# A change to a kernel

A Trainium2 kernel in Tile for eight cores. Each change is traced through the code before it is run; then its result is given, and at the end why.

## The inputs

From the reference program:

~~~python
D_MODEL = 1024
BATCH = 1
SEQ = 1024
DEPTH = 1
CHUNK = 64
N_META = 16
EPS = 1e-6
NEG = -1e30
ML_HEADS = 4
ML_DQK = 128
ML_DV = 256
ML_CONV = 4
GATE_CAP = 15.0
RT_HEADS = 4
RT_DQK = 128
RT_DV = 256
ROPE_BASE = 10000.0
D_MIX = ML_HEADS * ML_DV + RT_HEADS * RT_DV
COLUMN_SIZES = (
    ML_HEADS * ML_DQK,
    ML_HEADS * ML_DQK,
    ML_HEADS * ML_DV,
    ML_HEADS * ML_DV,
    ML_HEADS,
    ML_HEADS,
    RT_HEADS * RT_DQK,
    RT_HEADS * RT_DQK,
    RT_HEADS * RT_DV,
    RT_HEADS * RT_DV,
)
D_IN = sum(COLUMN_SIZES)
D_FF = 2816
FFN_CONV = 3
kernel_name = "hymba_mlstm_retention_convffn"
_drawn_inputs = setup_float32
def setup_float32(seed: int = 0) -> dict:
    key = jax.random.key(0)
    ks = jax.random.split(key, 20)
    f32 = jnp.float32
    nrm = lambda k, s, sc: jax.random.normal(k, s, f32) * sc
    return {
        "x": nrm(ks[0], (BATCH, SEQ, D_MODEL), 1.0),
        "meta_tokens": nrm(ks[1], (N_META, D_MODEL), 1.0),
        "norm_mix_g": 1.0 + nrm(ks[2], (DEPTH, D_MODEL), 0.02),
        "w_in": nrm(ks[3], (DEPTH, D_MODEL, D_IN), D_MODEL ** -0.5),
        "ml_conv_w": nrm(ks[4], (DEPTH, ML_CONV, 2 * ML_HEADS * ML_DQK), ML_CONV ** -0.5),
        "ml_b_i": nrm(ks[5], (DEPTH, ML_HEADS), 0.1),
        "ml_b_f": jnp.linspace(3.0, 6.0, ML_HEADS, dtype=f32)[None, :] + nrm(ks[6], (DEPTH, ML_HEADS), 0.1),
        "ml_norm_g": 1.0 + nrm(ks[7], (DEPTH, ML_HEADS * ML_DV), 0.02),
        "rt_norm_g": 1.0 + nrm(ks[8], (DEPTH, RT_HEADS * RT_DV), 0.02),
        "w_out": nrm(ks[9], (DEPTH, D_MIX, D_MODEL), D_MIX ** -0.5),
        "norm_ffn_g": 1.0 + nrm(ks[10], (DEPTH, D_MODEL), 0.02),
        "w_up": nrm(ks[11], (DEPTH, D_MODEL, D_FF), D_MODEL ** -0.5),
        "w_gate": nrm(ks[12], (DEPTH, D_MODEL, D_FF), D_MODEL ** -0.5),
        "ffn_conv_w": nrm(ks[13], (DEPTH, FFN_CONV, D_FF), FFN_CONV ** -0.5),
        "w_down": nrm(ks[14], (DEPTH, D_FF, D_MODEL), D_FF ** -0.5),
        "norm_final_g": 1.0 + nrm(ks[15], (D_MODEL,), 0.02),
    }
def setup_float32(seed=0):
    import zlib
    import numpy as np
    out = dict(_drawn_inputs(seed))
    spreads = {}
    factors = {'ml_b_i': 64.0,
     'ml_norm_g': 81.505,
     'rt_norm_g': 77.357,
     'norm_ffn_g': 12.533,
     'norm_final_g': 23.495}
    for name, (base, spread) in spreads.items():
        noise = np.random.default_rng([zlib.crc32(name.encode()), seed]).standard_normal(out[name].shape)
        drawn = base * np.exp(spread * noise) if base else spread * noise
        out[name] = __import__('jax').numpy.asarray(drawn.astype(out[name].dtype))
    for name, factor in factors.items():
        out[name] = (out[name] * factor).astype(out[name].dtype)
    return out
def setup_inputs():
    return {k: jnp.asarray(v).astype(jnp.bfloat16) for k, v in setup_float32(0).items()}
~~~

## The kernel

This version passes the check below. Parts that the changes do not touch are left out, as marked.

~~~python
import numpy as np
import ml_dtypes
import concourse.bass as bass
import concourse.tile as tile
from concourse import mybir
BF = mybir.dt.bfloat16
F32 = mybir.dt.float32
ACT = mybir.ActivationFunctionType
OP = mybir.AluOpType
AX = mybir.AxisListType
ALL = ("core_a", "core_b", "hbm")
GROUPS = [list(range(8))]
NEG = -1e30
EPS = 1e-6
T = 1040
def input_shard_spec():
    return {
        "w_up": (None, None, ALL),
        "w_gate": (None, None, ALL),
        "ffn_conv_w": (None, None, ALL),
    }
PC = {}
# ... lines 23 to 35 left out
        def put(k, v):
            a, b = PC[k]
            tab[c, :, a:b] = v
# ... lines 39 to 58 left out
def _rope():
    d = 128
    inv = (10000.0 ** (-np.arange(0, d, 2, dtype=np.float64) / d))
    pos = np.arange(T) + 48.0
    ang = pos[None, :] * inv[:, None]
    tab = np.zeros((2, 128, 2, T), np.float32)
    tab[0, :, 0, :] = 0.5
    tab[1, :, 0, :] = np.concatenate([np.cos(ang)] * 2, 0)
    tab[1, :, 1, :] = np.concatenate([np.sin(ang)] * 2, 0)
    return tab.astype(ml_dtypes.bfloat16)
def _cbf():
    ident = np.eye(128)
    P = np.zeros((128, 128))
# ... lines 72 to 75 left out
    E = np.zeros((128, 9, 128))
# ... lines 77 to 81 left out
def _cf32():
    tri = (np.arange(128)[:, None] <= np.arange(128)[None, :]).astype(np.float32)
    return np.concatenate([tri, np.eye(128), np.ones((128, 128))], 1).astype(np.float32)
def kernel(tc, ins, outs):
    nc = tc.nc
    out = outs[0]
    V, S, G, PE, SY = nc.vector, nc.scalar, nc.gpsimd, nc.tensor, nc.sync
    MM = PE.matmul
    pctab = _percore()
    d_pc = nc.inline_tensor(pctab, name="c_pc")
    d_rope = nc.inline_tensor(_rope(), name="c_rope")
    d_cb = nc.inline_tensor(_cbf(), name="c_bf")
    d_cf = nc.inline_tensor(_cf32(), name="c_f32")
    NPC = pctab.shape[2]
    pid = nc.partition_id()
    isrt = pid // 4
    head = pid % 4
    offqk = head * 128 + isrt * 3080
    offvo = head * 256 + isrt * 3080
# ... lines 101 to 103 left out
    with contextlib.ExitStack() as es:
        cp = es.enter_context(tc.sbuf_pool(name="const", bufs=1))
        ep_cm = tc.sbuf_pool(name="early", bufs=1)
        ep = ep_cm.__enter__()
        wk_cm = tc.sbuf_pool(name="worke", bufs=2)
        wk = wk_cm.__enter__()
# ... lines 110 to 113 left out
        misc = pgp.tile([128, 512], F32, name="misc")
        mpos = [0]
        def mcol(n):
            a = mpos[0]
            mpos[0] += n
            assert mpos[0] <= 512
            return misc[:, a:a + n]
        def ptp(shape, dt=BF):
            return pst.tile(shape, dt, name="tp", tag="tp")
        def pab(shape):
            return pat.tile(shape, BF, name="atb", tag="at")
        def pm(shape):
            return pmm.tile(shape, F32, name="mm", tag="mm")
        def pa(shape):
            return pat.tile(shape, F32, name="at", tag="at")
        xp_cm = tc.sbuf_pool(name="xp", bufs=1, side="right")
        xp = xp_cm.__enter__()
        xm = xp.tile([16, 1024], BF, name="xm")
        xb = [xp.tile([128, 1024], BF, name=f"xb{i}") for i in range(8)]
        wvo = ep.tile([128, 8, 512], BF, name="wvo")
        wqk = ep.tile([128, 8, 256], BF, name="wqk")
        wg = ep.tile([128, 8, 8], BF, name="wg")
        g1 = cp.tile([128, 8], BF, name="g1")
        cb = cp.tile([128, 1664], BF, name="cb")
        cf = cp.tile([128, 384], F32, name="cf")
        pc = cp.tile([128, NPC], F32, name="pc")
        rope = ep.tile([128, 2, T], BF, name="rope")
        vecs = cp.tile([64, 128], BF, name="vecs")
        b8 = cp.tile([128, 8], BF, name="b8")
        V.memset(vecs[:], 0.0)
        wr = w_in[0].rearrange("(k p) n -> p k n", p=128)
        cw = ins["ml_conv_w"]
        fcw = ins["ffn_conv_w"]
        S.dma_start(out=cb[:, 0:128], in_=d_cb[:, 0:128])
        SY.dma_start(out=xb[0][:], in_=x[0, 0:128, :])
        SY.dma_start(out=xb[1][:], in_=x[0, 128:256, :])
        S.dma_start(out=xm[:], in_=ins["meta_tokens"][:, :])
        SY.dma_start(out=xb[2][:], in_=x[0, 256:384, :])
        SY.dma_start(out=xb[3][:], in_=x[0, 384:512, :])
        SY.dma_start(out=g1[:], in_=ins["norm_mix_g"][0].rearrange("(k p) -> p k", p=128))
        SY.dma_start(out=wg[:], in_=wr[:, :, 3072:3080])
        SY.dma_start(out=pc[:], in_=d_pc[bass.ds(pid, 1), :, :].rearrange("a p n -> (a p) n"))
        SY.dma_start(out=xb[4][:], in_=x[0, 512:640, :])
        SY.dma_start(out=wvo[:, :, 0:256], in_=wr[:, :, bass.ds(offvo + 1024, 256)])
        for i in range(5, 8):
            SY.dma_start(out=xb[i][:], in_=x[0, i * 128:(i + 1) * 128, :])
        G.dma_start(out=b8[:, 0:4], in_=ins["ml_b_i"][0:1, :].broadcast_to([128, 4]))
        G.dma_start(out=b8[:, 4:8], in_=ins["ml_b_f"][0:1, :].broadcast_to([128, 4]))
        SY.dma_start(out=vecs[0:4, :], in_=cw[0][:, bass.ds(head * 128, 128)])
        SY.dma_start(out=vecs[4:8, :], in_=cw[0][:, bass.ds(head * 128 + 512, 128)])
        SY.dma_start(out=vecs[16:24, :], in_=ins["norm_ffn_g"][0].rearrange("(k p) -> k p", p=128))
        SY.dma_start(out=vecs[24:32, :], in_=ins["norm_final_g"][:].rearrange("(k p) -> k p", p=128))
        SY.dma_start(out=wqk[:, :, 0:128], in_=wr[:, :, bass.ds(offqk, 128)])
        SY.dma_start(out=wqk[:, :, 128:256], in_=wr[:, :, bass.ds(offqk + 512, 128)])
        SY.dma_start(out=cf[:], in_=d_cf[:, :])
        SY.dma_start(out=vecs[32:34, :], in_=ins["ml_norm_g"][0][bass.ds(head * 256, 256)].rearrange("(k p) -> k p", p=128))
        SY.dma_start(out=vecs[34:36, :], in_=ins["rt_norm_g"][0][bass.ds(head * 256, 256)].rearrange("(k p) -> k p", p=128))
        SY.dma_start(out=vecs[36:42, :], in_=fcw[0][:, 0:256].rearrange("t (m p) -> t m p", p=128))
        SY.dma_start(out=vecs[42:45, 0:96], in_=fcw[0][:, 256:352])
        SY.dma_start(out=cb[:, 128:1664], in_=d_cb[:, 128:1664])
        SY.dma_start(out=wvo[:, :, 256:512], in_=wr[:, :, bass.ds(offvo + 2048, 256)])
        SY.dma_start(out=rope[:], in_=d_rope[bass.ds(isrt, 1), :, :, :].rearrange("a p s t -> (a p) s t"))
        own = [cp.tile([66, 1024], BF, name=f"own{i}") for i in range(2)]
        for hf in range(2):
            SY.dma_start(out=own[hf][0:64, :], in_=x[0][bass.ds(pid * 64 + hf * 512, 64), :])
        SY.dma_start(out=own[0][64:66, :], in_=ins["meta_tokens"][14:16, :])
        wo = cp.tile([128, 16, 1024], BF, name="wo")
        wor = ins["w_out"][0].rearrange("(t p) n -> p t n", p=128)
        for i in range(4):
            SY.dma_start(out=wo[:, i * 4:(i + 1) * 4, :], in_=wor[:, i * 4:(i + 1) * 4, :])
        wu = cp.tile([128, 8, 704], BF, name="wu")
        SY.dma_start(out=wu[:, :, 0:352], in_=ins["w_up"][0].rearrange("(k p) n -> p k n", p=128))
        SY.dma_start(out=wu[:, :, 352:704], in_=ins["w_gate"][0].rearrange("(k p) n -> p k n", p=128))
        wd = cp.tile([128, 8, 3, 1024], BF, name="wd")
        wdr = ins["w_down"][0].rearrange("(c f) n -> f c n", c=8)
        for t in range(3):
            r = 128 if t < 2 else 96
            SY.dma_start(out=wd[0:r, 0:4, t, :], in_=wdr[t * 128:t * 128 + r, 0:4, :])
            SY.dma_start(out=wd[0:r, 4:8, t, :], in_=wdr[t * 128:t * 128 + r, 4:8, :])
        ident = cb[:, 0:128]
        Pm = cb[:, 128:256]
        maskb = cb[:, 256:384]
        onesb = cb[:, 384:512]
        Eh = cb[:, 512:1664].rearrange("p (c n) -> p c n", c=9)
        tri = cf[:, 0:128]
        identf = cf[:, 128:256]
        onesf = cf[:, 256:384]
        def pcc(k):
            a, b = PC[k]
            return pc[:, a:b]
        nhalf = cp.tile([128, 8], F32, name="nhalf")
        V.memset(nhalf[:], -0.5)
        lowc = cp.tile([9, 128], F32, name="lowc")
        V.memset(lowc[:], -3e38)
        lne = cp.tile([128, 2], F32, name="lne")
        V.memset(lne[:, 0:1], float(np.log(1e-6)))
        V.memset(lne[:, 1:2], 1.0)
        wgs = ep.tile([128, 8, 2], BF, name="wgs")
        def fold_g():
            V.tensor_tensor(wg[:], wg[:], g1[:].unsqueeze(2).broadcast_to([128, 8, 8]), OP.mult)
            wgt = ep.tile([128, 8, 8], F32, name="wgt")
            V.tensor_tensor(wgt[:], wg[:], pcc("oh")[:, None, :].broadcast_to([128, 8, 8]), OP.mult)
            with nc.allow_low_precision(reason="one-hot selection, a single non-zero term"):
              V.tensor_reduce(wgs[:], wgt[:].rearrange("p k (a b) -> p k a b", a=2), AX.X, OP.add)
        def fold_vo(h, eng, ks=range(8)):
            for k in ks:
                eng.tensor_scalar(wvo[:, k, h * 256:h * 256 + 256], wvo[:, k, h * 256:h * 256 + 256], g1[:, k:k + 1], None, OP.mult)
        def fold_qk():
            for k in range(8):
                V.tensor_scalar(wqk[:, k, :], wqk[:, k, :], g1[:, k:k + 1], None, OP.mult)
        vt = gn = dg = bsel = bi15 = None
        def params():
            nonlocal vt, gn, dg, bsel, bi15
            pv = pab([128, 64])
            PE.transpose(pv[:], vecs[:], ident[0:64, 0:64])
            vt = cp.tile([128, 64], F32, name="vt")
            V.tensor_copy(vt[:], pv[:])
            gn = cp.tile([128, 2], F32, name="gn")
            gtmp = cp.tile([128, 2], F32, name="gtmp")
            V.tensor_scalar(gtmp[:], vt[:, 34:36], pcc("f1"), None, OP.mult)
            V.scalar_tensor_tensor(gn[:], vt[:, 32:34], pcc("f"), gtmp[:], OP.mult, OP.add)
            weff = cp.tile([128, 8], F32, name="weff")
            V.scalar_tensor_tensor(weff[:], vt[:, 0:8], pcc("f"), pcc("d3"), OP.mult, OP.add)
            dg = cp.tile([128, 8, 128], BF, name="dg")
            for t in range(8):
                V.tensor_scalar(dg[:, t, :], ident, weff[:, t:t + 1], None, OP.mult)
        def bparams():
            nonlocal bsel, bi15
            bs8 = cp.tile([128, 8], F32, name="bs8")
            V.tensor_tensor(bs8[:], b8[:], pcc("oh"), OP.mult)
            bsel = cp.tile([128, 2], F32, name="bsel")
            V.tensor_reduce(bsel[:], bs8[:].rearrange("p (a b) -> p a b", a=2), AX.X, OP.add)
            bi15 = cp.tile([128, 1], F32, name="bi15")
            V.tensor_scalar(bi15[:], bsel[:, 0:1], 1.0 / 15.0, None, OP.mult)
        uT = ep.tile([128, 8, T], BF, name="uT")
        vaug = ep.tile([128, 9, 258], BF, name="vaug")
        gate = ep.tile([128, 9, 256], BF, name="gate")
        raw = ep.tile([128, 2, T + 3], BF, name="raw")
        qkT = ep.tile([128, 2, T], BF, name="qkT")
        qT = qkT[:, 0, :]
        kT = qkT[:, 1, :]
        V.memset(vaug[:, :, 256:258], 1.0)
        V.memset(raw[:, :, 0:3], 0.0)
        Cf = cp.tile([128, 257], F32, name="Cf")
        Cb = ep.tile([128, 8, 257], BF, name="Cb")
        def chunk_cols(c):
            return (0, 16) if c == 0 else (16 + (c - 1) * 128, 128)
        gpm = mcol(18).rearrange("p (c e) -> p c e", c=9)
        V.memset(gpm[:, 0, :], 0.0)
        fr = {}
        def front1(c):
            n = chunk_cols(c)[1]
            xin = xm if c == 0 else xb[c - 1]
            ss = wk.tile([128, 4], F32, name="ss", bufs=4)
            xn = wk.tile([128, 1024], BF, name="xn", bufs=3)
            fr[c] = (ss, xn, xin, n)
            S.activation(xn[:n], xin[:n], ACT.Square, accum_out=ss[:n, 0:1])
            V.tensor_scalar(ss[:n, 1:2], ss[:n, 0:1], 1.0 / 1024, EPS, OP.mult, OP.add)
            G.tensor_tensor(ss[:n, 2:3], ss[:n, 1:2], nhalf[:n, 0:1], OP.pow)
        def front2(c):
            ss, xn, xin, n = fr[c]
            V.tensor_scalar(xn[:n], xin[:n], ss[:n, 2:3], None, OP.mult)
            tp = pab([128, 8, 128])
            for k in range(8):
                PE.transpose(tp[:, k, 0:n], xn[:n, k * 128:(k + 1) * 128], ident[0:n, 0:n])
            fr[c] = (tp, n)
        def front3(c):
            tp, n = fr[c]
            c0 = chunk_cols(c)[0]
            if c >= 6:
                S.copy(uT[:, :, c0:c0 + n], tp[:, :, 0:n])
            else:
                V.tensor_copy(uT[:, :, c0:c0 + n], tp[:, :, 0:n])
        def gmm(c):
            c0, n = chunk_cols(c)
            for k in range(8):
                MM(gpm[:n, c, :], uT[:, k, c0:c0 + n], wgs[:, k, :], start=(k == 0), stop=(k == 7))
        vt_ = {}
        def vmm(c, first, last, pool):
            if first:
                vt_["v"] = (pool([128, 2, 256]), c)
            p, f = vt_["v"]
            c0, n = chunk_cols(c)
            for k in range(8):
                MM(p[:n, c - f, :], uT[:, k, c0:c0 + n], wvo[:, k, 0:256], start=(k == 0), stop=(k == 7))
            if last:
                S.copy(vaug[:n, f:c + 1, 0:256], p[:n, 0:c + 1 - f, :])
        def omm(c, first, last, pool):
            if first:
                vt_["o"] = (pool([128, 2, 256]), c)
            p, f = vt_["o"]
            c0, n = chunk_cols(c)
            for k in range(8):
                MM(p[:n, c - f, :], uT[:, k, c0:c0 + n], wvo[:, k, 256:512], start=(k == 0), stop=(k == 7))
            if last:
                m = c + 1 - f
                th = wk.tile([128, 2, 256], F32, name="th", tag="th", bufs=2)
                S.activation(th[:n, 0:m], p[:n, 0:m, :], ACT.Tanh, scale=0.5)
                Z = wk.tile([128, 2, 256], BF, name="Z", tag="r2", bufs=1)
                S.activation(Z[:n, 0:m], p[:n, 0:m, :], ACT.Identity, scale=pcc("f1h")[:n], bias=pcc("fh")[:n])
                S.activation(th[:n, 0:m], th[:n, 0:m], ACT.Copy, bias=1.0)
                G.tensor_tensor(gate[:n, f:c + 1, :], th[:n, 0:m], Z[:n, 0:m], OP.mult)
        def qk(c0, n):
            p = pm([128, 2, 256])
            for w in range(2):
                if w:
                    yield
                for k in range(8):
                    MM(p[:, w, 0:n], wqk[:, k, w * 128:(w + 1) * 128], uT[:, k, c0:c0 + n], start=(k == 0), stop=(k == 7))
            S.copy(raw[:, :, 3 + c0:3 + c0 + n], p[:, :, 0:n])
            yield
            a = pm([128, 2, 256])
            b = pm([128, 2, 256])
            for w in range(2):
                for t in range(4):
                    MM(a[:, w, 0:n], dg[:, w * 4 + t, :], raw[:, w, c0 + t:c0 + t + n], start=(t == 0), stop=(t == 3))
            for w in range(2):
                MM(b[:, w, 0:n], Pm, raw[:, w, 3 + c0:3 + c0 + n], start=True, stop=True)
            th = wk.tile([128, 2, 256], F32, name="thq", tag="th", bufs=2)
            S.activation(th[:, :, 0:n], a[:, :, 0:n], ACT.Tanh, scale=0.5)
            X = wk.tile([128, 2, 256], BF, name="X", bufs=1)
            V.scalar_tensor_tensor(X[:, :, 0:n], th[:, :, 0:n], pcc("fh"), rope[:, 0:1, c0:c0 + n].broadcast_to([128, 2, n]), OP.mult, OP.add)
            V.tensor_tensor(X[:, :, 0:n], a[:, :, 0:n], X[:, :, 0:n], OP.mult)
            r2 = wk.tile([128, 2, 256], BF, name="r2", tag="r2", bufs=1)
            V.tensor_tensor(r2[:, :, 0:n], b[:, :, 0:n], rope[:, 1:2, c0:c0 + n].broadcast_to([128, 2, n]), OP.mult)
            V.tensor_tensor(qkT[:, :, c0:c0 + n], X[:, :, 0:n], r2[:, :, 0:n], OP.add)
        def gates(gs):
            n = 9
            GB = wk.tile([128, 64], F32, name="GB", bufs=1)
            V.memset(GB[:], 0.0)
            gw = wk.tile([128, 6, 9], F32, name="gw", bufs=1)
            t1, LI, z, az, m0, lz = [gw[:, i, :] for i in range(6)]
            V.tensor_scalar(z, gpm[:, :, 1], bsel[:, 1:2], None, OP.add)
            V.scalar_tensor_tensor(az, z, -1.0, z, OP.mult, OP.min)
            S.activation(lz, az, ACT.Exp)
            S.activation(t1, gpm[:, :, 0], ACT.Tanh, scale=1.0 / 15, bias=bi15[:])
            V.scalar_tensor_tensor(m0, z, 0.0, pcc("ftab"), OP.min, OP.mult)
            V.tensor_tensor(m0, m0, pcc("lgtab"), OP.add)
# ... lines 352 to 363 left out
            Bc = wk.tile([128, 9], F32, name="Bc", bufs=1)
# ... lines 365 to 368 left out
            M = wk.tile([9, 128], F32, name="M", bufs=1)
# ... lines 370 to 373 left out
            mr = wk.tile([1, 64], F32, name="mr", bufs=1)
            V.memset(mr[:], 0.0)
            V.memset(mr[:, 0:1], NEG)
            prs = wk.tile([1, 32], F32, name="prs", bufs=1)
# ... lines 378 to 387 left out
            mpc = wk.tile([9, 1], F32, name="mpc", bufs=1)
            V.tensor_copy(mpc[:], pcol[0:9])
            nmu = wk.tile([9, 128], F32, name="nmu", bufs=1)
            Rs = wk.tile([128, 128], BF, name="Rs", bufs=1)
# ... lines 392 to 396 left out
            mid = wk.tile([9, 128], BF, name="mid", bufs=1)
# ... lines 398 to 400 left out
            bc = wk.tile([128, 48], F32, name="bc", bufs=1)
# ... lines 402 to 405 left out
            gx = wk.tile([128, 5, 9], F32, name="gx", bufs=1)
# ... lines 407 to 415 left out
        yy = [wk.tile([128, 4, 256], BF, name="yA", bufs=1), cp.tile([128, 4, 256], BF, name="yB")]
        snd = [cp.tile([128, 8, 2, 66], BF, name="sndA"), cp.tile([128, 8, 2, 64], BF, name="sndB")]
        def attn0(gs):
            Rs, Gs, bc, enm, wc, dec = gs
            D = mcol(16)[0:16]
            MM(D, Eh[:, 0, 0:16], Rs[:, 0:16], start=True, stop=False)
            MM(D, ident[:, 0:16], maskb[:, 0:16], start=False, stop=True)
            W = wk.tile([16, 16], BF, name="W0", bufs=1)
            S.activation(W[:], D, ACT.Exp, bias=Gs[0:16, 0:1])
            s = mcol(16)[0:16]
            MM(s, kT[:, 0:16], qT[:, 0:16], start=True, stop=True)
            sT = wk.tile([16, 16], BF, name="sT0", bufs=1)
            V.tensor_tensor(sT[:], s, W[:], OP.mult)
            tk = ptp([128, 8, 128])
            PE.transpose(tk[0:16, 0, :], kT[:, 0:16], ident)
            kw = wk.tile([16, 128], BF, name="kw0", bufs=1)
            V.tensor_scalar(kw[:], tk[0:16, 0, :], wc[0:16, 0:1], None, OP.mult)
            yield
            Z = pa([128, 256])
            dn = mcol(2)
            MM(Z[:], kw[:], vaug[0:16, 0, 0:256], start=True, stop=True)
            MM(dn[:, 0:1], kw[:], vaug[0:16, 0, 256:257], start=True, stop=True)
            MM(dn[0:16, 1:2], sT[:], vaug[0:16, 0, 256:257], start=True, stop=True)
            V.tensor_copy(Cf[:, 0:256], Z[:])
            V.tensor_copy(Cf[:, 256:257], dn[:, 0:1])
            S.copy(Cb[:, 0, :], Cf[:])
            H = pa([16, 256])
            MM(H[:], sT[:], vaug[0:16, 0, 0:256], start=True, stop=True)
            st = wk.tile([16, 6], F32, name="st0", bufs=1)
            V.bn_stats(st[:], H[:])
            mv = wk.tile([16, 2], F32, name="mv0", bufs=1)
            V.bn_aggr(mv[:], st[:])
            ad = wk.tile([16, 4], F32, name="ad0", bufs=1)
            V.tensor_copy(ad[:, 3:4], dn[0:16, 1:2])
            V.scalar_tensor_tensor(ad[:, 0:1], ad[:, 3:4], pcc("fe2")[0:16], ad[:, 3:4], OP.mult, OP.mult)
            V.scalar_tensor_tensor(ad[:, 1:2], ad[:, 0:1], enm[0:16, 0:1], mv[:, 1:2], OP.max, OP.add)
            G.tensor_tensor(ad[:, 2:3], ad[:, 1:2], nhalf[0:16, 0:1], OP.pow)
            y = wk.tile([16, 256], BF, name="y0", bufs=1)
            V.tensor_scalar(y[:], H[:], mv[:, 0:1], ad[:, 2:3], OP.subtract, OP.mult)
            V.tensor_tensor(y[:], y[:], gate[0:16, 0, :], OP.mult)
            yield
            tk = ptp([128, 8, 128])
            for t in range(2):
                PE.transpose(tk[:, 1 + t, 0:16], y[:, t * 128:(t + 1) * 128], ident[0:16, 0:16])
            for t in range(2):
                V.tensor_scalar(snd[0][:, :, t, 0:2], tk[:, 1 + t:2 + t, 14:16].broadcast_to([128, 8, 2]), gn[:, t:t + 1], None, OP.mult)
        def attn(hf, gs):
# ... lines 463 to 470 left out
            W = wk.tile([128, 4, 128], BF, name="W", bufs=1)
# ... lines 472 to 476 left out
            E = wk.tile([128, 4, 128], BF, name="E", bufs=1)
# ... lines 478 to 484 left out
            kw = wk.tile([128, 4, 128], BF, name="kw", bufs=1)
# ... lines 486 to 497 left out
            dns = wk.tile([128, 8], F32, name="dns", bufs=1)
            V.tensor_copy(dns[:, 0:nk], dnu[:, 0:nk])
            for jp in range(2):
                U = pa([128, 2, 256])
# ... lines 502 to 517 left out
            st = wk.tile([128, 4, 6], F32, name="st", bufs=1)
            mv = wk.tile([128, 4, 2], F32, name="mv", bufs=1)
            ad = wk.tile([128, 4, 4], F32, name="ad", bufs=1)
# ... lines 521 to 524 left out
            for jp in range(2):
                H = pa([128, 2, 256])
# ... lines 527 to 551 left out
            for jp in range(2):
                p0 = jp * 2
                p1 = p0 + 2
                H = Hs[jp]
# ... lines 556 to 559 left out
            for jp in range(2):
                p0 = jp * 2
                th = ptp([128, 2, 2, 128])
                for jj in range(2):
                    for t in range(2):
                        PE.transpose(th[:, t, jj, :], y[:, p0 + jj, t * 128:(t + 1) * 128], ident)
                s0 = p0 * 2
                V.tensor_scalar(sd[:, s0:s0 + 4, 0, o:o + 64], th[:, 0].rearrange("p j (a b) -> p (j a) b", a=2), gn[:, 0:1], None, OP.mult)
                S.activation(sd[:, s0:s0 + 4, 1, o:o + 64], th[:, 1].rearrange("p j (a b) -> p (j a) b", a=2), ACT.Copy, scale=gn[:, 1:2])
                if jp == 0:
                    yield
            send(hf)
            yield
        rh = [cp.tile([128, 8, 2, 66], BF, name="rhA"), cp.tile([128, 8, 2, 64], BF, name="rhB")]
        def xchg(dst, src, pat, a2a=True):
            with tc.collective(replica_groups=GROUPS, shared_outs=[dst], sems=1) as cc:
                (rv,) = cc.sems
                if a2a:
                    inc = cc.remote_dma_broadcast_einops(dst, src, remote_sem=rv, rearrange=pat)
                else:
                    inc = cc.remote_dma_broadcast_einops(dst, src, remote_sem=rv, repeat=pat)
                cc.wait_inc(rv, inc, acquire=[dst])
        halves = [[1, 2, 3, 4], [5, 6, 7, 8]]
        pieces = [[(0, 16), (16, 256), (272, 256)], [(528, 256), (784, 256)]]
        def send(hf):
            xchg(rh[hf][:].rearrange("p r t n -> p r (t n)"), snd[hf][:].rearrange("p r t n -> p r (t n)"), "R p S f -> S p R f")
        L = [1, 2, 0, 3, 4, 5, 6, 7, 8]
        with tc.manual_schedule(engines={mybir.EngineType.DVE, mybir.EngineType.Activation, mybir.EngineType.PE}):
            for i in range(11):
                if i < 9:
                    front1(L[i])
                if 1 <= i < 10:
                    front2(L[i - 1])
                if i >= 2:
                    front3(L[i - 2])
                if i == 4:
                    fold_g()
                    bparams()
                    for c in L[0:3]:
                        gmm(c)
                if i > 4:
                    gmm(L[i - 2])
                if i == 8:
                    fold_vo(0, V, range(4))
                if i == 9:
                    fold_vo(0, V, range(4, 8))
                    vmm(1, True, False, pm)
                if i == 10:
                    vmm(2, False, True, pm)
        xp_cm.__exit__(None, None, None)
        lp1 = es.enter_context(tc.sbuf_pool(name="late1", bufs=1, side="right", reuse_waits="tile"))
        h1 = [lp1.tile([128, 8, 66], F32, name="h1A"), lp1.tile([128, 8, 64], F32, name="h1B")]
        us = [lp1.tile([128, 8, 64], BF, name=f"us{i}") for i in range(2)]
        uh = lp1.tile([128, 8, 2], BF, name="uh")
        sqt = lp1
        sml = [lp1.tile([66, 72], F32, name=f"sml{i}") for i in range(2)]
        ua = [lp1.tile([128, 8, 8, 64], BF, name="ua0")]
        def rstd_mm(sq, n, hf):
            pss = mcol(1)
            for k in range(8):
                MM(pss[0:n], sq[:, k, 0:n], onesb[:, 0:1], start=(k == 0), stop=(k == 7))
            rc = sml[hf][:, 68:70]
            V.tensor_scalar(rc[0:n, 0:1], pss[0:n], 1.0 / 1024, EPS, OP.mult, OP.add)
            G.tensor_tensor(rc[0:n, 1:2], rc[0:n, 0:1], nhalf[0:n, 0:1], OP.pow)
            return rc
        def mix(hf):
            n = 66 if hf == 0 else 64
            no = n - 64
            xo = pmm.tile([128, 8, 66], BF, name="xo", tag="mm")
            for k in range(8):
                PE.transpose(xo[:, k, 0:n], own[hf][0:n, k * 128:(k + 1) * 128], ident[0:n, 0:n])
            h = h1[hf]
            if no:
                S.copy(h[:, :, 2:66], xo[:, :, 0:64])
                V.tensor_copy(h[:, :, 0:2], xo[:, :, 64:66])
            else:
                S.copy(h[:], xo[:, :, 0:64])
            yield
            for b in range(2):
                p = pm([128, 4, 66])
                for m in range(4):
# ... lines 641 to 643 left out
                    for kt in range(16):
                        MM(p[:, m, 0:n], wo[:, kt, nt * 128:(nt + 1) * 128], rh[hf][:, kt // 2, kt % 2, :], start=(kt == 0), stop=(kt == 15))
                V.tensor_tensor(h[:, b * 4:b * 4 + 4, :], h[:, b * 4:b * 4 + 4, :], p[:, :, 0:n], OP.add)
                if b == 0:
                    sq = sqt.tile([128, 8, 66], BF, name="sq", tag="sq")
                    hg = sqt.tile([128, 8, 66], F32, name="hg", tag="hg")
                S.activation(sq[:, b * 4:b * 4 + 4, 0:n], h[:, b * 4:b * 4 + 4, :], ACT.Square)
                V.tensor_tensor(hg[:, b * 4:b * 4 + 4, 0:n], h[:, b * 4:b * 4 + 4, :], vt[:, 16 + b * 4:20 + b * 4].unsqueeze(2).broadcast_to([128, 4, n]), OP.mult)
                yield
            rc = rstd_mm(sq, n, hf)
            yield
            dgr = sml[hf]
            V.tensor_scalar(dgr[0:n, 0:n], identf[0:n, 0:n], rc[0:n, 1:2], None, OP.mult)
            pb = pm([128, 66])
            MM(pb[:, 0:n], onesf[0:n, :], dgr[0:n, 0:n], start=True, stop=True)
            V.tensor_tensor(us[hf][:], hg[:, :, no:n], pb[:, None, no:n].broadcast_to([128, 8, 64]), OP.mult)
            if no:
                V.tensor_tensor(uh[:], hg[:, :, 0:2], pb[:, None, 0:2].broadcast_to([128, 8, 2]), OP.mult)
            xchg(ua[hf][:].rearrange("p r k n -> p r (k n)"), us[hf][:].rearrange("p k n -> p (k n)"), "R p f -> S p R f", a2a=False)
            yield
        man = tc.manual_schedule(engines={mybir.EngineType.PE})
        man.__enter__()
        gs = []
        gg = gates(gs)
        n_ = next
        n_(gg)
        params()
        fold_qk()
        fold_vo(1, G)
        qs = [qk(*p) for p in pieces[0]]
        qb = [qk(*p) for p in pieces[1]]
        vmm(3, True, False, pm)
        vmm(4, False, True, pm)
        n_(qs[0])
        n_(qs[0])
        n_(gg)
        vmm(0, True, True, pm)
        n_(qs[1])
        n_(gg)
        n_(qs[1])
        n_(qs[0], None)
        n_(gg)
        n_(qs[2])
        n_(gg)
        n_(qs[2])
        n_(gg, None)
        n_(qs[1], None)
        n_(qs[2], None)
        a0 = attn0(gs)
        n_(a0)
        A = attn(0, gs)
        n_(A)
        omm(0, True, True, pm)
        omm(1, True, False, pm)
        n_(A)
        n_(a0)
        omm(2, False, True, pm)
        n_(A)
        omm(3, True, False, pm)
        n_(A)
        omm(4, False, True, pm)
        vmm(5, True, False, pm)
        n_(A)
        vmm(6, False, True, pm)
        n_(A)
        vmm(7, True, False, pm)
        n_(A)
        vmm(8, False, True, pm)
        n_(A)
        n_(qb[0])
# ... lines 714 to 722 left out
        B = attn(1, gs)
# ... lines 724 to 729 left out
        omm(5, True, False, pm)
        n_(m0)
        n_(B)
        omm(6, False, True, pm)
        n_(m0)
        n_(B)
        omm(7, True, False, pm)
        n_(B)
        omm(8, False, True, pm)
        n_(B)
        n_(B)
# ... lines 741 to 747 left out
        ua.append(lp.tile([128, 8, 8, 64], BF, name="ua1"))
        wk = es.enter_context(tc.sbuf_pool(name="workl", bufs=2, reuse_waits="tile"))
        upS = lp.tile([128, 3, 2 + 1024], BF, name="upS")
        asd = [lp.tile([128, 8, 3, 64], BF, name="asd0"), lp.tile([128, 8, 3, 64], BF, name="asd1")]
        for hf in range(2):
            V.memset(asd[hf][96:128, :, 2, :], 0.0)
        ard = [lp.tile([128, 8, 3, 64], BF, name=f"ard{i}") for i in range(2)]
        def ffn(hf):
            for m in range(3):
                r = 128 if m < 2 else 96
                if m or hf:
                    yield
# ... lines 760 to 779 left out
                def cw_(t):
                    i = 36 + t * 2 + m if m < 2 else 42 + t
                    return vt[0:r, i:i + 1]
                a0 = wk.tile([128, 512], F32, name="a0")
                V.tensor_scalar(a0[0:r], upS[0:r, m, o:o + 512], cw_(0), None, OP.mult)
                a1 = wk.tile([128, 512], F32, name="a1")
                V.scalar_tensor_tensor(a1[0:r], upS[0:r, m, o + 1:o + 513], cw_(1), a0[0:r], OP.mult, OP.add)
                a2 = wk.tile([128, 512], F32, name="a2")
                V.scalar_tensor_tensor(a2[0:r], upS[0:r, m, o + 2:o + 514], cw_(2), a1[0:r], OP.mult, OP.add)
                th = wk.tile([128, 512], F32, name="thf")
                S.activation(th[0:r], a2[0:r], ACT.Tanh, scale=0.5)
                sl = wk.tile([128, 512], F32, name="sl")
# ... lines 792 to 800 left out
        yo = [lp.tile([128, 512], BF, name=f"yo{i}") for i in range(2)]
        ya = [lp.tile([128, 8, 512], BF, name=f"ya{i}") for i in range(2)]
        def down(hf):
# ... lines 804 to 814 left out
            y = wk.tile([128, 8, 64], F32, name="yf", bufs=1)
            V.tensor_tensor(y[:], h1[hf][:, :, no:no + 64], p[:], OP.add)
            sq = sqt.tile([128, 8, 66], BF, name="sq", tag="sq")
            S.activation(sq[:, :, 0:64], y[:], ACT.Square)
            yg = wk.tile([128, 4, 2, 64], F32, name="yg", bufs=1)
# ... lines 820 to 826 left out
            rc = lp.tile([128, 2], F32, name=f"rc{hf}")
# ... lines 828 to 861 left out
~~~

## The check

Each version is built for the chip and then run in the instruction-level simulator with its race detector on. The run must end, and the outputs must be finite and agree with the reference within bounds. A version can fail by a data race, a semaphore race, a deadlock, NaN or inf, wrong values, a read of memory that it has not written, or a refusal by the build. The simulator fills memory that was never written with NaN and refuses most reads of bytes that still belong to an earlier tile. Tile gives a tile its slot at its first write; tiles of one tag take their slots in the order in which the code first writes them, while other ready work may be reordered; a deadlock over slots is found when the kernel is built.

## Change 1, to the kernel above

~~~diff
--- before.py
+++ after.py
@@ -128,8 +128,8 @@
             return pat.tile(shape, F32, name="at", tag="at")
         xp_cm = tc.sbuf_pool(name="xp", bufs=1, side="right")
         xp = xp_cm.__enter__()
-        xm = xp.tile([16, 1024], BF, name="xm")
-        xb = [xp.tile([128, 1024], BF, name=f"xb{i}") for i in range(8)]
+        xown = xp.tile([128, 1024], BF, name="xown", bufs=1)
+        xm = xp.tile([16, 1024], BF, name="xm", bufs=1)
         wvo = ep.tile([128, 8, 512], BF, name="wvo")
         wqk = ep.tile([128, 8, 256], BF, name="wqk")
         wg = ep.tile([128, 8, 8], BF, name="wg")
@@ -145,51 +145,47 @@
         cw = ins["ml_conv_w"]
         fcw = ins["ffn_conv_w"]
         S.dma_start(out=cb[:, 0:128], in_=d_cb[:, 0:128])
-        SY.dma_start(out=xb[0][:], in_=x[0, 0:128, :])
-        SY.dma_start(out=xb[1][:], in_=x[0, 128:256, :])
+        SY.dma_start(out=xown[:], in_=x[0][bass.ds(pid * 128, 128), :])
         S.dma_start(out=xm[:], in_=ins["meta_tokens"][:, :])
-        SY.dma_start(out=xb[2][:], in_=x[0, 256:384, :])
-        SY.dma_start(out=xb[3][:], in_=x[0, 384:512, :])
         SY.dma_start(out=g1[:], in_=ins["norm_mix_g"][0].rearrange("(k p) -> p k", p=128))
+        SY.dma_start(out=wvo[:, :, 0:256], in_=wr[:, :, bass.ds(offvo + 1024, 256)])
         SY.dma_start(out=wg[:], in_=wr[:, :, 3072:3080])
         SY.dma_start(out=pc[:], in_=d_pc[bass.ds(pid, 1), :, :].rearrange("a p n -> (a p) n"))
-        SY.dma_start(out=xb[4][:], in_=x[0, 512:640, :])
-        SY.dma_start(out=wvo[:, :, 0:256], in_=wr[:, :, bass.ds(offvo + 1024, 256)])
-        for i in range(5, 8):
-            SY.dma_start(out=xb[i][:], in_=x[0, i * 128:(i + 1) * 128, :])
+        SY.dma_start(out=wvo[:, :, 256:512], in_=wr[:, :, bass.ds(offvo + 2048, 256)])
         G.dma_start(out=b8[:, 0:4], in_=ins["ml_b_i"][0:1, :].broadcast_to([128, 4]))
         G.dma_start(out=b8[:, 4:8], in_=ins["ml_b_f"][0:1, :].broadcast_to([128, 4]))
-        SY.dma_start(out=vecs[0:4, :], in_=cw[0][:, bass.ds(head * 128, 128)])
-        SY.dma_start(out=vecs[4:8, :], in_=cw[0][:, bass.ds(head * 128 + 512, 128)])
-        SY.dma_start(out=vecs[16:24, :], in_=ins["norm_ffn_g"][0].rearrange("(k p) -> k p", p=128))
-        SY.dma_start(out=vecs[24:32, :], in_=ins["norm_final_g"][:].rearrange("(k p) -> k p", p=128))
         SY.dma_start(out=wqk[:, :, 0:128], in_=wr[:, :, bass.ds(offqk, 128)])
-        SY.dma_start(out=wqk[:, :, 128:256], in_=wr[:, :, bass.ds(offqk + 512, 128)])
-        SY.dma_start(out=cf[:], in_=d_cf[:, :])
-        SY.dma_start(out=vecs[32:34, :], in_=ins["ml_norm_g"][0][bass.ds(head * 256, 256)].rearrange("(k p) -> k p", p=128))
-        SY.dma_start(out=vecs[34:36, :], in_=ins["rt_norm_g"][0][bass.ds(head * 256, 256)].rearrange("(k p) -> k p", p=128))
-        SY.dma_start(out=vecs[36:42, :], in_=fcw[0][:, 0:256].rearrange("t (m p) -> t m p", p=128))
-        SY.dma_start(out=vecs[42:45, 0:96], in_=fcw[0][:, 256:352])
-        SY.dma_start(out=cb[:, 128:1664], in_=d_cb[:, 128:1664])
-        SY.dma_start(out=wvo[:, :, 256:512], in_=wr[:, :, bass.ds(offvo + 2048, 256)])
-        SY.dma_start(out=rope[:], in_=d_rope[bass.ds(isrt, 1), :, :, :].rearrange("a p s t -> (a p) s t"))
+        def loads2():
+            SY.dma_start(out=wqk[:, :, 128:256], in_=wr[:, :, bass.ds(offqk + 512, 128)])
+            SY.dma_start(out=vecs[0:4, :], in_=cw[0][:, bass.ds(head * 128, 128)])
+            SY.dma_start(out=vecs[4:8, :], in_=cw[0][:, bass.ds(head * 128 + 512, 128)])
+            SY.dma_start(out=vecs[16:24, :], in_=ins["norm_ffn_g"][0].rearrange("(k p) -> k p", p=128))
+            SY.dma_start(out=vecs[24:32, :], in_=ins["norm_final_g"][:].rearrange("(k p) -> k p", p=128))
+            SY.dma_start(out=cf[:], in_=d_cf[:, :])
+            SY.dma_start(out=vecs[32:34, :], in_=ins["ml_norm_g"][0][bass.ds(head * 256, 256)].rearrange("(k p) -> k p", p=128))
+            SY.dma_start(out=vecs[34:36, :], in_=ins["rt_norm_g"][0][bass.ds(head * 256, 256)].rearrange("(k p) -> k p", p=128))
+            SY.dma_start(out=vecs[36:42, :], in_=fcw[0][:, 0:256].rearrange("t (m p) -> t m p", p=128))
+            SY.dma_start(out=vecs[42:45, 0:96], in_=fcw[0][:, 256:352])
+            SY.dma_start(out=cb[:, 128:1664], in_=d_cb[:, 128:1664])
+            SY.dma_start(out=rope[:], in_=d_rope[bass.ds(isrt, 1), :, :, :].rearrange("a p s t -> (a p) s t"))
         own = [cp.tile([66, 1024], BF, name=f"own{i}") for i in range(2)]
-        for hf in range(2):
-            SY.dma_start(out=own[hf][0:64, :], in_=x[0][bass.ds(pid * 64 + hf * 512, 64), :])
-        SY.dma_start(out=own[0][64:66, :], in_=ins["meta_tokens"][14:16, :])
         wo = cp.tile([128, 16, 1024], BF, name="wo")
-        wor = ins["w_out"][0].rearrange("(t p) n -> p t n", p=128)
-        for i in range(4):
-            SY.dma_start(out=wo[:, i * 4:(i + 1) * 4, :], in_=wor[:, i * 4:(i + 1) * 4, :])
         wu = cp.tile([128, 8, 704], BF, name="wu")
-        SY.dma_start(out=wu[:, :, 0:352], in_=ins["w_up"][0].rearrange("(k p) n -> p k n", p=128))
-        SY.dma_start(out=wu[:, :, 352:704], in_=ins["w_gate"][0].rearrange("(k p) n -> p k n", p=128))
         wd = cp.tile([128, 8, 3, 1024], BF, name="wd")
-        wdr = ins["w_down"][0].rearrange("(c f) n -> f c n", c=8)
-        for t in range(3):
-            r = 128 if t < 2 else 96
-            SY.dma_start(out=wd[0:r, 0:4, t, :], in_=wdr[t * 128:t * 128 + r, 0:4, :])
-            SY.dma_start(out=wd[0:r, 4:8, t, :], in_=wdr[t * 128:t * 128 + r, 4:8, :])
+        def loads3():
+            for hf in range(2):
+                SY.dma_start(out=own[hf][0:64, :], in_=x[0][bass.ds(pid * 64 + hf * 512, 64), :])
+            SY.dma_start(out=own[0][64:66, :], in_=ins["meta_tokens"][14:16, :])
+            wor = ins["w_out"][0].rearrange("(t p) n -> p t n", p=128)
+            for i in range(4):
+                SY.dma_start(out=wo[:, i * 4:(i + 1) * 4, :], in_=wor[:, i * 4:(i + 1) * 4, :])
+            SY.dma_start(out=wu[:, :, 0:352], in_=ins["w_up"][0].rearrange("(k p) n -> p k n", p=128))
+            SY.dma_start(out=wu[:, :, 352:704], in_=ins["w_gate"][0].rearrange("(k p) n -> p k n", p=128))
+            wdr = ins["w_down"][0].rearrange("(c f) n -> f c n", c=8)
+            for t in range(3):
+                r = 128 if t < 2 else 96
+                SY.dma_start(out=wd[0:r, 0:4, t, :], in_=wdr[t * 128:t * 128 + r, 0:4, :])
+                SY.dma_start(out=wd[0:r, 4:8, t, :], in_=wdr[t * 128:t * 128 + r, 4:8, :])
         ident = cb[:, 0:128]
         Pm = cb[:, 128:256]
         maskb = cb[:, 256:384]
@@ -210,17 +206,10 @@
         V.memset(lne[:, 1:2], 1.0)
         wgs = ep.tile([128, 8, 2], BF, name="wgs")
         def fold_g():
-            V.tensor_tensor(wg[:], wg[:], g1[:].unsqueeze(2).broadcast_to([128, 8, 8]), OP.mult)
             wgt = ep.tile([128, 8, 8], F32, name="wgt")
             V.tensor_tensor(wgt[:], wg[:], pcc("oh")[:, None, :].broadcast_to([128, 8, 8]), OP.mult)
             with nc.allow_low_precision(reason="one-hot selection, a single non-zero term"):
               V.tensor_reduce(wgs[:], wgt[:].rearrange("p k (a b) -> p k a b", a=2), AX.X, OP.add)
-        def fold_vo(h, eng, ks=range(8)):
-            for k in ks:
-                eng.tensor_scalar(wvo[:, k, h * 256:h * 256 + 256], wvo[:, k, h * 256:h * 256 + 256], g1[:, k:k + 1], None, OP.mult)
-        def fold_qk():
-            for k in range(8):
-                V.tensor_scalar(wqk[:, k, :], wqk[:, k, :], g1[:, k:k + 1], None, OP.mult)
         vt = gn = dg = bsel = bi15 = None
         def params():
             nonlocal vt, gn, dg, bsel, bi15
@@ -245,7 +234,16 @@
             V.tensor_reduce(bsel[:], bs8[:].rearrange("p (a b) -> p a b", a=2), AX.X, OP.add)
             bi15 = cp.tile([128, 1], F32, name="bi15")
             V.tensor_scalar(bi15[:], bsel[:, 0:1], 1.0 / 15.0, None, OP.mult)
-        uT = ep.tile([128, 8, T], BF, name="uT")
+        uo = xp.tile([128, 8, 128], BF, name="uo")
+        u0 = ep.tile([128, 8, 16], BF, name="u0")
+        uT = [ep.tile([128, 8, 4, 128], BF, name=f"uT{i}") for i in range(2)]
+        def ul(c, k):
+            return u0[:, k, :] if c == 0 else uT[k // 4][:, c - 1, k % 4, :]
+        def ur(c0, n, k):
+            if n == 16:
+                return u0[:, k, :]
+            c = (c0 - 16) // 128
+            return uT[k // 4][:, c:c + n // 128, k % 4, :]
         vaug = ep.tile([128, 9, 258], BF, name="vaug")
         gate = ep.tile([128, 9, 256], BF, name="gate")
         raw = ep.tile([128, 2, T + 3], BF, name="raw")
@@ -260,34 +258,22 @@
             return (0, 16) if c == 0 else (16 + (c - 1) * 128, 128)
         gpm = mcol(18).rearrange("p (c e) -> p c e", c=9)
         V.memset(gpm[:, 0, :], 0.0)
-        fr = {}
-        def front1(c):
-            n = chunk_cols(c)[1]
-            xin = xm if c == 0 else xb[c - 1]
-            ss = wk.tile([128, 4], F32, name="ss", bufs=4)
-            xn = wk.tile([128, 1024], BF, name="xn", bufs=3)
-            fr[c] = (ss, xn, xin, n)
+        def front(xin, n, dst):
+            ss = wk.tile([128, 4], F32, name="ss", bufs=2)
+            xn = xp.tile([128, 1024], BF, name="xn", bufs=2)
             S.activation(xn[:n], xin[:n], ACT.Square, accum_out=ss[:n, 0:1])
             V.tensor_scalar(ss[:n, 1:2], ss[:n, 0:1], 1.0 / 1024, EPS, OP.mult, OP.add)
             G.tensor_tensor(ss[:n, 2:3], ss[:n, 1:2], nhalf[:n, 0:1], OP.pow)
-        def front2(c):
-            ss, xn, xin, n = fr[c]
             V.tensor_scalar(xn[:n], xin[:n], ss[:n, 2:3], None, OP.mult)
-            tp = pab([128, 8, 128])
-            for k in range(8):
-                PE.transpose(tp[:, k, 0:n], xn[:n, k * 128:(k + 1) * 128], ident[0:n, 0:n])
-            fr[c] = (tp, n)
-        def front3(c):
-            tp, n = fr[c]
-            c0 = chunk_cols(c)[0]
-            if c >= 6:
-                S.copy(uT[:, :, c0:c0 + n], tp[:, :, 0:n])
-            else:
-                V.tensor_copy(uT[:, :, c0:c0 + n], tp[:, :, 0:n])
+            for hh in range(2):
+                tp = pab([128, 4, 128])
+                for k in range(4):
+                    PE.transpose(tp[:, k, 0:n], xn[:n, (hh * 4 + k) * 128:(hh * 4 + k + 1) * 128], ident[0:n, 0:n])
+                V.tensor_tensor(dst[:, hh * 4:hh * 4 + 4, :], tp[:, :, 0:n], g1[:, hh * 4:hh * 4 + 4].unsqueeze(2).broadcast_to([128, 4, n]), OP.mult)
         def gmm(c):
             c0, n = chunk_cols(c)
             for k in range(8):
-                MM(gpm[:n, c, :], uT[:, k, c0:c0 + n], wgs[:, k, :], start=(k == 0), stop=(k == 7))
+                MM(gpm[:n, c, :], ul(c, k), wgs[:, k, :], start=(k == 0), stop=(k == 7))
         vt_ = {}
         def vmm(c, first, last, pool):
             if first:
@@ -295,7 +281,7 @@
             p, f = vt_["v"]
             c0, n = chunk_cols(c)
             for k in range(8):
-                MM(p[:n, c - f, :], uT[:, k, c0:c0 + n], wvo[:, k, 0:256], start=(k == 0), stop=(k == 7))
+                MM(p[:n, c - f, :], ul(c, k), wvo[:, k, 0:256], start=(k == 0), stop=(k == 7))
             if last:
                 S.copy(vaug[:n, f:c + 1, 0:256], p[:n, 0:c + 1 - f, :])
         def omm(c, first, last, pool):
@@ -304,7 +290,7 @@
             p, f = vt_["o"]
             c0, n = chunk_cols(c)
             for k in range(8):
-                MM(p[:n, c - f, :], uT[:, k, c0:c0 + n], wvo[:, k, 256:512], start=(k == 0), stop=(k == 7))
+                MM(p[:n, c - f, :], ul(c, k), wvo[:, k, 256:512], start=(k == 0), stop=(k == 7))
             if last:
                 m = c + 1 - f
                 th = wk.tile([128, 2, 256], F32, name="th", tag="th", bufs=2)
@@ -313,13 +299,30 @@
                 S.activation(Z[:n, 0:m], p[:n, 0:m, :], ACT.Identity, scale=pcc("f1h")[:n], bias=pcc("fh")[:n])
                 S.activation(th[:n, 0:m], th[:n, 0:m], ACT.Copy, bias=1.0)
                 G.tensor_tensor(gate[:n, f:c + 1, :], th[:n, 0:m], Z[:n, 0:m], OP.mult)
+        vop = {}
+        def vo1(c, pool):
+            n = chunk_cols(c)[1]
+            p = vop[c] = pool([128, 512])
+            for k in range(4):
+                MM(p[:n], ul(c, k), wvo[:, k, :], start=(k == 0), stop=False)
+        def vo2(c):
+            n = chunk_cols(c)[1]
+            p = vop[c]
+            for k in range(4, 8):
+                MM(p[:n], ul(c, k), wvo[:, k, :], start=False, stop=(k == 7))
+            V.tensor_copy(vaug[:n, c, 0:256], p[:n, 0:256])
+            th = wk.tile([128, 256], F32, name="tho", tag="tho", bufs=2)
+            S.activation(th[:n], p[:n, 256:512], ACT.Tanh, scale=0.5)
+            Z = wk.tile([128, 256], BF, name="Zo", tag="Zo", bufs=2)
+            S.activation(Z[:n], p[:n, 256:512], ACT.Identity, scale=pcc("f1h")[:n], bias=pcc("fh")[:n])
+            V.scalar_tensor_tensor(gate[:n, c, :], th[:n], 1.0, Z[:n], OP.add, OP.mult)
         def qk(c0, n):
             p = pm([128, 2, 256])
             for w in range(2):
                 if w:
                     yield
                 for k in range(8):
-                    MM(p[:, w, 0:n], wqk[:, k, w * 128:(w + 1) * 128], uT[:, k, c0:c0 + n], start=(k == 0), stop=(k == 7))
+                    MM(p[:, w, 0:n], wqk[:, k, w * 128:(w + 1) * 128], ur(c0, n, k), start=(k == 0), stop=(k == 7))
             S.copy(raw[:, :, 3 + c0:3 + c0 + n], p[:, :, 0:n])
             yield
             a = pm([128, 2, 256])
@@ -583,29 +586,19 @@
         pieces = [[(0, 16), (16, 256), (272, 256)], [(528, 256), (784, 256)]]
         def send(hf):
             xchg(rh[hf][:].rearrange("p r t n -> p r (t n)"), snd[hf][:].rearrange("p r t n -> p r (t n)"), "R p S f -> S p R f")
-        L = [1, 2, 0, 3, 4, 5, 6, 7, 8]
         with tc.manual_schedule(engines={mybir.EngineType.DVE, mybir.EngineType.Activation, mybir.EngineType.PE}):
-            for i in range(11):
-                if i < 9:
-                    front1(L[i])
-                if 1 <= i < 10:
-                    front2(L[i - 1])
-                if i >= 2:
-                    front3(L[i - 2])
-                if i == 4:
-                    fold_g()
-                    bparams()
-                    for c in L[0:3]:
-                        gmm(c)
-                if i > 4:
-                    gmm(L[i - 2])
-                if i == 8:
-                    fold_vo(0, V, range(4))
-                if i == 9:
-                    fold_vo(0, V, range(4, 8))
-                    vmm(1, True, False, pm)
-                if i == 10:
-                    vmm(2, False, True, pm)
+            front(xown, 128, uo)
+            V.memset(wqk[:, 0, 128:129], 0.0)
+            loads2()
+            with tc.collective(replica_groups=GROUPS, shared_outs=[uT[0][:], uT[1][:]], sems=2) as cc:
+                for i in range(2):
+                    inc = cc.remote_dma_broadcast_einops(uT[i][:].rearrange("p r k n -> p r (k n)"), uo[:, i * 4:i * 4 + 4, :].rearrange("p k n -> p (k n)"), remote_sem=cc.sems[i], repeat="R p f -> S p R f")
+                for i in range(2):
+                    cc.wait_inc(cc.sems[i], inc, acquire=[uT[i][:]])
+            front(xm, 16, u0)
+            fold_g()
+            bparams()
+        loads3()
         xp_cm.__exit__(None, None, None)
         lp1 = es.enter_context(tc.sbuf_pool(name="late1", bufs=1, side="right", reuse_waits="tile"))
         h1 = [lp1.tile([128, 8, 66], F32, name="h1A"), lp1.tile([128, 8, 64], F32, name="h1B")]
@@ -666,49 +659,53 @@
         gs = []
         gg = gates(gs)
         n_ = next
-        n_(gg)
-        params()
-        fold_qk()
-        fold_vo(1, G)
         qs = [qk(*p) for p in pieces[0]]
         qb = [qk(*p) for p in pieces[1]]
-        vmm(3, True, False, pm)
-        vmm(4, False, True, pm)
+        vo1(1, pm)
+        vo1(2, pm)
+        vo1(3, pm)
+        vo1(4, pa)
+        vo2(1)
+        for c in range(9):
+            gmm(c)
+        n_(gg)
+        vo2(2)
+        vo2(3)
+        vo2(4)
+        n_(gg)
+        vo1(0, pa)
+        vo2(0)
         n_(qs[0])
         n_(qs[0])
         n_(gg)
-        vmm(0, True, True, pm)
+        params()
+        n_(qs[1])
         n_(qs[1])
         n_(gg)
-        n_(qs[1])
         n_(qs[0], None)
-        n_(gg)
         n_(qs[2])
         n_(gg)
+        n_(qs[1], None)
         n_(qs[2])
         n_(gg, None)
-        n_(qs[1], None)
         n_(qs[2], None)
         a0 = attn0(gs)
         n_(a0)
         A = attn(0, gs)
         n_(A)
-        omm(0, True, True, pm)
-        omm(1, True, False, pm)
+        vmm(5, True, False, pm)
         n_(A)
         n_(a0)
-        omm(2, False, True, pm)
-        n_(A)
-        omm(3, True, False, pm)
-        n_(A)
-        omm(4, False, True, pm)
-        vmm(5, True, False, pm)
-        n_(A)
         vmm(6, False, True, pm)
         n_(A)
         vmm(7, True, False, pm)
         n_(A)
         vmm(8, False, True, pm)
+        n_(A)
+        omm(5, True, False, pm)
+        n_(A)
+        omm(6, False, True, pm)
+        n_(A)
         n_(A)
         n_(qb[0])
         n_(qb[0])
@@ -727,10 +724,8 @@
         n_(qb[1], None)
         for _ in range(6):
             n_(m0)
-        omm(5, True, False, pm)
         n_(m0)
         n_(B)
-        omm(6, False, True, pm)
         n_(m0)
         n_(B)
         omm(7, True, False, pm)
~~~

### Trace

1. The hunks, in order.
   - `xb` is replaced by `xown` [128,1024]; `xm` stays in `xp`.
   - Loads are reordered: the second `wvo` half moves earlier, and the rest move into `loads2()` and `loads3()`.
   - `fold_g` loses its `g1` product; `fold_vo` and `fold_qk` go.
   - `uT` becomes two [128,8,4,128] tiles, with `u0`, `uo` and the accessors `ul`, `ur`.
   - `front1/2/3` become `front`, with `xn` in `xp` and `ss` with two buffers.
   - `gmm`, `vmm`, `omm` and `qk` read through the accessors.
   - `vo1`/`vo2` are new: one `[128, 512]` F32 bank per chunk, tags `mm` or `at`, and new tags `tho` and `Zo`.
   - The front loop becomes one `front`, a gating memset, `loads2()`, a two-semaphore broadcast, `front(xm, 16, u0)` and `loads3()`.
   - The main sequence of `gg`, `qs`, `A` and `omm` steps is reordered.

2. Is `g1` still applied exactly once? `front` ends with `V.tensor_tensor(dst..., tp..., g1[...]..., OP.mult)`. The feature index is (hh*4+k)*128+p, and `g1` is loaded as "(k p) -> p k", so the columns hh*4..hh*4+3 match. All three weight folds are removed together. The product u·g1·w remains, with a different bf16 rounding place only.

3. Operands of `front`. For `xown`, n=128: `tp` is [128,4,128] BF, 1024 bytes in a bank; transposes write 128 even, aligned elements. The multiply has one PSUM input (`tp`) and one SBUF input (`g1`), and an SBUF output [128,4,128]. For `xm`, n=16: `tp[:, :, 0:16]` and `u0[:, 0:4, :]` agree. All 128 feature partitions are written, because a transpose of [16,128] gives [128,16]. `G.tensor_tensor(... OP.pow)` touches SBUF only, as the Trainium skill's PSUM page demands of GpSimd.

4. Who writes each byte of `uT`? Core r loads rows r*128..r*128+127 and produces `uo`. Send i takes `uo[:, i*4:i*4+4, :]`, 512 elements per partition, into `uT[i]` viewed as [128,8,512]. This has the rank and pattern of the existing `ua` exchange, "R p f -> S p R f". `ul(c,k)` reads `uT[k//4][:, c-1, k%4, :]`: c=1,k=0 is core 0, half 0; c=5,k=6 is core 4, half 1, slot 2; c=8,k=7 is core 7, half 1, slot 3. Indices are in range.

5. Semaphores of the broadcast. Each half has its own `cc.sems[i]`. `inc` is overwritten by the second call, so does the wait on `cc.sems[0]` use a wrong amount? Both halves have equal shape and the same number of senders, so the amounts are equal. Each wait acquires its own `uT[i]`. Separate semaphores mean that one half's arrivals cannot fill the other's count.

6. `ur` by hand: (0,16) gives `u0`; (16,256) gives c=0, `uT[..][:, 0:2, k, :]`; (272,256) gives 2:4; (528,256) gives 4:6; (784,256) gives 6:8. The moving operand is [128,2,128], 256 columns in the order of `p[:, w, 0:256]`. The counts agree; whether the builder wants equal ranks is not shown here. The hardware operand is a pattern of several steps, so nothing printed makes it illegal.

7. The gating memset. `V.memset(wqk[:, 0, 128:129], 0.0)` is followed by the DMA to `wqk[:, :, 128:256]`. This overlap is a write after write that Tile orders, and the DMA replaces the zeros before `qk` reads them. Could the SP queue block behind it for ever? The memset follows the first `front`, which needs `xown`, `cb[:, 0:128]` and `g1`, all loaded earlier. No cycle.

8. Late loads. `params()` reads `vecs`, and `gates` may read `cf` and `cb`; all are loaded in `loads2()`, called before, but for `cb[:, 0:128]`, which is loaded earlier. `own`, `wo`, `wu` and `wd` are filled by `loads3()` before `mix` and `ffn` are traced. `wg` and `pc` precede `fold_g`. No reader precedes its writer in the code.

9. Accumulation in `vo1`/`vo2`. k=0 starts, k=1..3 continue, k=4..7 finish, in a whole 2048-byte bank. Between `vo1(1, pm)` and `vo2(1)` other starts go to other tiles, and the PSUM page says that `first_mm` clears only its own bank. The `gmm` groups all lie in `misc` and each ends before the next begins. No partial sum is cut.

10. Evacuation. `vo2` copies `p[:n, 0:256]` on VectorE while ScalarE reads columns 256:512 of the same bank. Is that a bank conflict? The PSUM page counts two engines reading one bank and quadrant as a collision, but Tile serialises same-bank accesses of two engines within a tensor. `gate` becomes (tanh+1)*Z, the formula that `omm` makes in two instructions. Chunk 0 writes rows 0:16 of `vaug` and `gate`, the rows `attn0` reads.

11. PSUM slots. Three `mm` banks are open at `vo1(3, pm)`, plus one `at` bank at `vo1(4, pa)`. Later `n_(qs[2])` opens `p`, and `n_(qs[1], None)` asks for `a` and `b` before `n_(qs[2])` ends `p`: three `mm` tiles again. With two `mm` slots PE's fixed order would deadlock; with three it closes. The pool lines are among those left out. `gates` is also partly left out, and its first step now runs while chunks 2, 3 and 4 hold banks.

12. Generator counts. `gg` had five steps and a final one; now one after `gmm`, one after `vo2(4)`, one after two `qs[0]` steps, one after `qs[1]`, one after `qs[2]`, then the final one: the same six. `A` has eight steps before `qb[0]` in both versions. `raw` for piece 1 is copied before piece 0's convolution, and piece 0 before piece 1's. `params()` sets `dg` before `n_(qs[0], None)`. It now follows three `gg` steps; the printed `gates` lines use `bsel` and `bi15`, from `bparams()`, not `vt` or `dg`.

13. Gates of chunks 5 to 8. `omm(5)` and `omm(6)` move into `A`; `omm(7)` and `omm(8)` stay. Each gate chunk has one writer: 0..4 from `vo2`, 5..8 from `omm`. `vmm` covers 5..8 and `vo2` covers 0..4 of `vaug`.

14. Source reuse. `uo` lives in `xp`, closed after the broadcast, and `late1` takes that side. Can a late outgoing read of `uo` meet a write of `h1` or `us`? The remote DMA is traced with `uo` as its source, so the tile's release depends on that accessor, and the pool has `reuse_waits="tile"`. How the sender's completion is counted is not printed; no line shows it missing.

15. Space. `uT` was 16640 bytes and is 16384+256=16640. `xp` falls from 18432 to 10240. `wk` loses 6144 for `xn` and gains 3072 for `tho` and `Zo`. Nothing grows overall.

16. Weighing. No printed line gives a certain fault. The open point is the number of `mm` and `at` slots (a build-time deadlock), then the reuse of `uo`. The riskiest new access is the remote write of `uT`, closed by `cc.wait_inc(cc.sems[i], inc, acquire=[uT[i][:]])`. The forecast is a pass, with a slot deadlock as the main alternative.

Verdict before the run: it passes the check (chance of passing: 70 in 100).

### Result

The version passed the check.

## Why change 1 passed

A near version read memory that it had not written, or went out of bounds:

~~~text
concourse.bass_interp.WorkerFailure: Worker process crashed during simulation: 1 (exit code 1), 2 (exit code 1), 3 (exit code 1), 4 (exit code 1), 5 (exit code 1), 6 (exit code 1), 7 (exit code 1), 8 (exit code 1)
Worker 1 raised RuntimeError: Attempt to read data for sbuf tensor Cf_173 (id: 35) accessed memory that's uninitialized
(The other workers' errors are in this exception's `raised`, and on stderr.)
~~~

From that version to this one:

~~~diff
--- before.py
+++ after.py
@@ -694,5 +694,4 @@
         A = attn(0, gs)
         n_(A)
-        n_(A)
         vmm(5, True, False, pm)
         n_(A)
@@ -707,4 +706,5 @@
         n_(A)
         omm(6, False, True, pm)
+        n_(A)
         n_(A)
         n_(qb[0])
~~~

The place that the near version broke is the order in which `attn0` and `attn(0, gs)` are stepped. The printed first writes of `Cf` are `V.tensor_copy(Cf[:, 0:256], Z[:])` and the copy to `Cf[:, 256:257]`. Both stand after `attn0`'s first `yield`, so only the second `n_(a0)` issues them.

In this version two steps of `A` come before that `n_(a0)`: the one after `A = attn(0, gs)` and the one after `vmm(5, True, False, pm)`. The kernel before the change also had two, with `omm(0, ...)` and `omm(1, ...)` between them.

The near version had one more `n_(A)` in front of `vmm(5, ...)`, so three steps of `A` preceded the second `n_(a0)`. Its run stopped on `Cf_173`, "accessed memory that's uninitialized". The differing lines move that one step to after `omm(6, False, True, pm)` and keep eight before `qb[0]`.

The reading line is in the left-out part of `attn`. The third step is the only one that stands before the second `n_(a0)` in the near version and after it in this one, so the refused read is in that step. The deciding rule is that, among the accesses of one tile, Tile takes the data dependencies from the traced order: a read emitted before its first writer gets no dependency on it, and, as the message shows, the simulator refused this read of bytes never written.

On a chip. No chip run of this version is shown, and a pass in the simulator leaves that open.

The trace in hindsight. The forecast was right, but no step tested the place that the near version broke. Step 12 came closest: "`A` has eight steps before `qb[0]` in both versions" is a correct recount, yet it counts the steps without placing the second `n_(a0)`, which must come before the third of them here.



Step 11's slot doubt is settled: the build found no deadlock with three `mm` tiles open at `vo1(3, pm)`. Step 6's doubt about ranks is settled too. Step 14's reuse of `uo` raised nothing in this run; its argument was partly a guess about how sends are counted. In step 5, the waits hold through `acquire`: `cc.wait_inc` itself executes nothing, and later reads and writes of `uT[i]` wait. Steps 11 and 12 rested partly on left-out pool and `gates` lines.

To carry over. When a change re-interleaves generators that emit kernel code, check for each tile they share that the step with its first write is still called before the step with its first read; equal step totals do not show this.
